# Mixer prologue: order of the gate-weight split and the first x transposes on the scalar and vector engines, with some tidying in the mixer and the expert stage

A Trainium2 kernel in raw Bass, reviewed for correctness before it was run.

## The reference

~~~python
import jax, jax.numpy as jnp
from jax import lax
import numpy as np
D_MODEL = 1024
BATCH = 1
SEQ = 2048
DEPTH = 1
D_MIX = D_MODEL
D_MLSTM = D_MIX // 2
D_CONV = D_MIX - D_MLSTM
N_MLSTM_HEADS = 4
HEAD_DIM = D_MLSTM // N_MLSTM_HEADS
CONV_WIDTH = 3
CHUNK = 128
N_EXPERTS = 16
N_GROUPS = 4
EXPERTS_PER_GROUP = N_EXPERTS // N_GROUPS
TOP_K = 2
D_FF_EXPERT = D_MODEL // 2
EXPERT_BLOCK = 128
LN_EPS = 1e-5
ALPHA = (2 * DEPTH) ** 0.25
BETA = (8 * DEPTH) ** -0.25
OFF_Q = 0
OFF_K = OFF_Q + D_MLSTM
OFF_V = OFF_K + D_MLSTM
OFF_O = OFF_V + D_MLSTM
OFF_I = OFF_O + D_MLSTM
OFF_F = OFF_I + N_MLSTM_HEADS
OFF_B = OFF_F + N_MLSTM_HEADS
OFF_C = OFF_B + D_CONV
OFF_X = OFF_C + D_CONV
P_IN = OFF_X + D_CONV
kernel_name = "hybrid_mlstm_shortconv_grouped_moe_deepnorm"
def layer_norm(x, g, b):
    xf = x.astype(jnp.float32)
    mu = xf.mean(-1, keepdims=True)
    var = jnp.square(xf - mu).mean(-1, keepdims=True)
    return ((xf - mu) * lax.rsqrt(var + LN_EPS) * g.astype(jnp.float32) + b.astype(jnp.float32)).astype(x.dtype)
def mlstm_cell(q, k, v, i_pre, f_pre):
    b, s, h, dh = q.shape
    nc = s // CHUNK
    f32 = jnp.float32
    def chunks(t):
        return t.astype(f32).reshape(b, nc, CHUNK, h, -1).transpose(0, 3, 1, 2, 4)
    q = chunks(q)
    k = chunks(k) * (dh ** -0.5)
    v = chunks(v)
    ig = chunks(i_pre[..., None])[..., 0]
    logf = jax.nn.log_sigmoid(chunks(f_pre[..., None])[..., 0])
    a = jnp.cumsum(logf, axis=-1)
    g = a[..., -1]
    w_end = g[..., None] - a + ig
    m_loc = w_end.max(-1)
    e_end = jnp.exp(w_end - m_loc[..., None])
    c_loc = jnp.einsum('bhcsk,bhcsv->bhckv', k * e_end[..., None], v)
    n_loc = jnp.einsum('bhcs,bhcsk->bhck', e_end, k)
    def step(carry, xs):
        c_prev, n_prev, m_prev = carry
        c_l, n_l, m_l, g_c = xs
        m_new = jnp.maximum(g_c + m_prev, m_l)
        s_prev = jnp.exp(g_c + m_prev - m_new)
        s_loc = jnp.exp(m_l - m_new)
        c_new = s_prev[..., None, None] * c_prev + s_loc[..., None, None] * c_l
        n_new = s_prev[..., None] * n_prev + s_loc[..., None] * n_l
        return (c_new, n_new, m_new), (c_prev, n_prev, m_prev)
    init = (jnp.zeros((b, h, dh, dh), f32), jnp.zeros((b, h, dh), f32), jnp.zeros((b, h), f32))
    xs = (jnp.moveaxis(c_loc, 2, 0), jnp.moveaxis(n_loc, 2, 0), jnp.moveaxis(m_loc, 2, 0), jnp.moveaxis(g, 2, 0))
    _, (c_st, n_st, m_st) = lax.scan(step, init, xs)
    c_st = jnp.moveaxis(c_st, 0, 2)
    n_st = jnp.moveaxis(n_st, 0, 2)
    m_st = jnp.moveaxis(m_st, 0, 2)
    causal = jnp.tril(jnp.ones((CHUNK, CHUNK), dtype=bool))
    log_d = jnp.where(causal, a[..., :, None] - a[..., None, :] + ig[..., None, :], -jnp.inf)
    log_inter = a + m_st[..., None]
    m_out = jnp.maximum(log_inter, log_d.max(-1))
    dmat = jnp.exp(log_d - m_out[..., None])
    s_qk = jnp.einsum('bhcjd,bhcsd->bhcjs', q, k) * dmat
    e_inter = jnp.exp(log_inter - m_out)
    num = jnp.einsum('bhcjs,bhcsv->bhcjv', s_qk, v) + e_inter[..., None] * jnp.einsum('bhcjk,bhckv->bhcjv', q, c_st)
    den = s_qk.sum(-1) + e_inter * jnp.einsum('bhcjk,bhck->bhcj', q, n_st)
    h_t = num / jnp.maximum(jnp.abs(den), jnp.exp(-m_out))[..., None]
    return h_t.transpose(0, 2, 3, 1, 4).reshape(b, s, h, dh)
def hybrid_mixer(x, w_in, b_in, conv_w, mh_g, w_out):
    b, s, _ = x.shape
    p = x @ w_in + b_in
    q = p[..., OFF_Q:OFF_K].reshape(b, s, N_MLSTM_HEADS, HEAD_DIM)
    k = p[..., OFF_K:OFF_V].reshape(b, s, N_MLSTM_HEADS, HEAD_DIM)
    v = p[..., OFF_V:OFF_O].reshape(b, s, N_MLSTM_HEADS, HEAD_DIM)
    o = p[..., OFF_O:OFF_I]
    i_pre = p[..., OFF_I:OFF_F]
    f_pre = p[..., OFF_F:OFF_B]
    h = mlstm_cell(q, k, v, i_pre, f_pre)
    mu = h.mean(-1, keepdims=True)
    var = jnp.square(h - mu).mean(-1, keepdims=True)
    h = (h - mu) * lax.rsqrt(var + LN_EPS) * mh_g.astype(jnp.float32).reshape(N_MLSTM_HEADS, HEAD_DIM)
    y_m = (jax.nn.sigmoid(o.astype(jnp.float32)) * h.reshape(b, s, D_MLSTM)).astype(x.dtype)
    gate_b = p[..., OFF_B:OFF_C]
    gate_c = p[..., OFF_C:OFF_X]
    xc = p[..., OFF_X:P_IN]
    u = gate_c * xc
    conv = lax.conv_general_dilated(u, conv_w[:, None, :].astype(u.dtype), window_strides=(1,),
                                    padding=[(CONV_WIDTH - 1, 0)], dimension_numbers=('NWC', 'WIO', 'NWC'),
                                    feature_group_count=D_CONV)
    y_c = gate_b * conv
    return jnp.concatenate([y_m, y_c], axis=-1) @ w_out
def grouped_moe(x, router_w, router_b, w_gate, w_up, w_down):
    b, s, d = x.shape
    n = b * s
    xf = x.reshape(n, d)
    probs = jax.nn.softmax((xf @ router_w).astype(jnp.float32) + router_b.astype(jnp.float32), axis=-1)
    pg = probs.reshape(n, N_GROUPS, EXPERTS_PER_GROUP)
    grp = jnp.argmax(lax.top_k(pg, TOP_K)[0].sum(-1), axis=-1)
    in_grp = jnp.take_along_axis(pg, grp[:, None, None], axis=1)[:, 0]
    top_p, top_local = lax.top_k(in_grp, TOP_K)
    expert_idx = grp[:, None] * EXPERTS_PER_GROUP + top_local
    gates = top_p / top_p.sum(-1, keepdims=True)
    flat_e = expert_idx.reshape(-1)
    order = jnp.argsort(flat_e)
    e_sorted = flat_e[order]
    tok_sorted = order // TOP_K
    gate_sorted = gates.reshape(-1)[order]
    counts = jnp.bincount(flat_e, length=N_EXPERTS)
    padded = (counts + EXPERT_BLOCK - 1) // EXPERT_BLOCK * EXPERT_BLOCK
    pad_end = jnp.cumsum(padded)
    pad_start = pad_end - padded
    start = jnp.cumsum(counts) - counts
    dest = pad_start[e_sorted] + (jnp.arange(n * TOP_K) - start[e_sorted])
    n_blocks = (n * TOP_K + EXPERT_BLOCK - 1) // EXPERT_BLOCK + N_EXPERTS
    buf = jnp.zeros((n_blocks * EXPERT_BLOCK, d), x.dtype).at[dest].set(xf[tok_sorted])
    block_expert = jnp.minimum(
        jnp.searchsorted(pad_end, jnp.arange(n_blocks) * EXPERT_BLOCK, side='right'), N_EXPERTS - 1)
    def expert_block(args):
        xb, e = args
        hdn = jax.nn.silu(xb @ w_gate[e]) * (xb @ w_up[e])
        return hdn @ w_down[e]
    y_buf = lax.map(expert_block, (buf.reshape(n_blocks, EXPERT_BLOCK, d), block_expert)).reshape(-1, d)
    y = y_buf[dest] * gate_sorted[:, None].astype(x.dtype)
    return jnp.zeros_like(xf).at[tok_sorted].add(y).reshape(b, s, d)
def setup_inputs(seed: int = 0) -> dict:
    key = jax.random.key(seed)
    ks = jax.random.split(key, 16)
    f32 = jnp.float32
    x = jax.random.normal(ks[0], (BATCH, SEQ, D_MODEL), f32)
    col_scale = jnp.ones((P_IN,), f32).at[OFF_V:OFF_O].set(BETA).at[OFF_X:P_IN].set(BETA)
    w_in = jax.random.normal(ks[1], (DEPTH, D_MODEL, P_IN), f32) * (D_MODEL ** -0.5) * col_scale
    b_in = (0.02 * jax.random.normal(ks[2], (DEPTH, P_IN), f32)).at[:, OFF_F:OFF_B].add(
        jnp.linspace(3.0, 6.0, N_MLSTM_HEADS, dtype=f32))
    conv_w = jax.random.normal(ks[3], (DEPTH, CONV_WIDTH, D_CONV), f32) * (CONV_WIDTH ** -0.5)
    mh_norm_g = 1.0 + 0.02 * jax.random.normal(ks[4], (DEPTH, D_MLSTM), f32)
    w_out = jax.random.normal(ks[5], (DEPTH, D_MIX, D_MODEL), f32) * (D_MIX ** -0.5) * BETA
    ln_mix_g = 1.0 + 0.02 * jax.random.normal(ks[6], (DEPTH, D_MODEL), f32)
    ln_mix_b = 0.02 * jax.random.normal(ks[7], (DEPTH, D_MODEL), f32)
    router_w = jax.random.normal(ks[8], (D_MODEL, N_EXPERTS), f32) * (D_MODEL ** -0.5)
    router_b = 0.01 * jax.random.normal(ks[9], (N_EXPERTS,), f32)
    w_gate = jax.random.normal(ks[10], (DEPTH, N_EXPERTS, D_MODEL, D_FF_EXPERT), f32) * (D_MODEL ** -0.5)
    w_up = jax.random.normal(ks[11], (DEPTH, N_EXPERTS, D_MODEL, D_FF_EXPERT), f32) * (D_MODEL ** -0.5)
    w_down = jax.random.normal(ks[12], (DEPTH, N_EXPERTS, D_FF_EXPERT, D_MODEL), f32) * (D_FF_EXPERT ** -0.5) * BETA
    ln_moe_g = 1.0 + 0.02 * jax.random.normal(ks[13], (DEPTH, D_MODEL), f32)
    ln_moe_b = 0.02 * jax.random.normal(ks[14], (DEPTH, D_MODEL), f32)
    return {"x": x, "w_in": w_in, "b_in": b_in, "conv_w": conv_w, "mh_norm_g": mh_norm_g, "w_out": w_out,
            "ln_mix_g": ln_mix_g, "ln_mix_b": ln_mix_b, "router_w": router_w, "router_b": router_b,
            "w_gate": w_gate, "w_up": w_up, "w_down": w_down, "ln_moe_g": ln_moe_g, "ln_moe_b": ln_moe_b}
def reference(x, w_in, b_in, conv_w, mh_norm_g, w_out, ln_mix_g, ln_mix_b, router_w, router_b,
              w_gate, w_up, w_down, ln_moe_g, ln_moe_b):
    for l in range(DEPTH):
        mix = hybrid_mixer(x, w_in[l], b_in[l], conv_w[l], mh_norm_g[l], w_out[l])
        x = layer_norm(ALPHA * x + mix, ln_mix_g[l], ln_mix_b[l])
        ffn = grouped_moe(x, router_w, router_b, w_gate[l], w_up[l], w_down[l])
        x = layer_norm(ALPHA * x + ffn, ln_moe_g[l], ln_moe_b[l])
    return x
_drawn_inputs = setup_inputs
def setup_inputs(seed=0):
    import zlib
    import numpy as np
    out = dict(_drawn_inputs(seed))
    spreads = {}
    factors = {'mh_norm_g': 3.752, 'ln_moe_g': 2.744, 'ln_moe_b': 2.873}
    for name, (base, spread) in spreads.items():
        noise = np.random.default_rng([zlib.crc32(name.encode()), seed]).standard_normal(out[name].shape)
        drawn = base * np.exp(spread * noise) if base else spread * noise
        out[name] = __import__('jax').numpy.asarray(drawn.astype(out[name].dtype))
    for name, factor in factors.items():
        out[name] = (out[name] * factor).astype(out[name].dtype)
    return out
~~~

## The kernel before

This version passed the check below.

Parts that the change does not touch are left out, as marked.

~~~python
import concourse.bass as bass
from concourse import mybir
from contextlib import ExitStack
P = 128
F32 = mybir.dt.float32
F32R = mybir.dt.float32r
BF16 = mybir.dt.bfloat16
I32 = mybir.dt.int32
ALU = mybir.AluOpType
ACT = mybir.ActivationFunctionType
AX_ = mybir.AxisListType
LN_EPS = 1e-5
BANK = 512
MASKED = -1e30
LOWEST = -3e38
EXP_AND_LN = 6
def tensors(nc, ctx, stage):
    def sb(name, shape, dt=F32):
        return ctx.enter_context(nc.sbuf_tensor(f"{stage}_{name}", shape, dt))
    def ps(name, shape, dt=F32):
        return ctx.enter_context(nc.psum_tensor(f"{stage}_{name}", shape, dt))
    def sem(name):
        return ctx.enter_context(nc.semaphore(f"{stage}_{name}"))
    return sb, ps, sem
def wait_apart(engine, carrier, sem, value):
    engine.wait_ge(sem, value)
    engine.sem_inc(carrier, 1)
class Order:
    def __init__(self, engine, sem, per_turn, before=0):
        self.engine, self.sem, self.per_turn, self.before, self.n = engine, sem, per_turn, before, 0
    def step(self, instruction):
# ... lines 32 to 35 left out
    def wait(self, turn=0):
        self.engine.wait_ge(*self.due(turn))
def mixer(nc, keep, x, w_in, b_in, conv_w, mh_g, w_out, ln_g, ln_b, x1_dram, acc_dram, alpha):
    S, D = x.shape
    DM = w_out.shape[0] // 2
    NH = 4
    DH = DM // NH
    TAPS = conv_w.shape[0]
    GT = BANK
    NG = S // GT
    NT = GT // P
    KC = D // P
    KH = KC // 2
    OFF_I = 4 * DM
    OFF_F = OFF_I + NH
    OFF_B = OFF_F + NH
    OFF_C = OFF_B + DM
    OFF_X = OFF_C + DM
    QB, KB, VB, OB, CB, XB, BB, OUT0, OUT1 = range(9)
    BLOCK_COL = {QB: 0, KB: DM, VB: 2 * DM, OB: 3 * DM, CB: OFF_C, XB: OFF_X, BB: OFF_B, OUT0: 0, OUT1: BANK}
    BY_CHANNEL = (QB, KB, CB, XB, BB)
    BY_ACT = (QB, CB)
    NB = 9
    ST = 2 * NB
    FULL = NB * NT
    N_ACT = len(BY_ACT) * NT
    N_DVE = FULL - N_ACT
    assert DH == P and D == 2 * BANK and DM == BANK and NT == NH and TAPS == 3
    W = DH + 1
    SLOT = {}
# ... lines 66 to 69 left out
    LAST_Y = 14
# ... lines 71 to 73 left out
    SIGMOID_STAGE = (8, 9, 11, 12)
    Y_CONV = 2 * BB + 1
# ... lines 76 to 82 left out
    with ctx:
# ... lines 84 to 89 left out
        GC = 32 + NH
# ... lines 91 to 94 left out
        V = sb("values", [P, NT, NH, W])
        OG = sb("o_gate", [P, NT, DM])
        CUR = keep.conv_or_residual
        CT = CUR[:, 0:NT * GT].rearrange("p (t n) -> p t n", t=NT)
        U = CUR[:, NT * GT:].rearrange("p (t n) -> p t n", t=NT)
        R = CUR[:, 0:NT * D].rearrange("p (t n) -> p t n", t=NT)
        lnb = keep.ln_bias
        halo = sb("u_halo", [P, NT, 2])
        XN = sb("x_rows", [P, 2, D])
        IG, FF, BR, CM = (sb(n, [NH, GT]) for n in ("row_i", "row_f", "row_b", "row_max"))
        MS = sb("row_m", [NH, NT + 1])
        GM = sb("row_g", [NH, NT])
        SPR = sb("row_decay", [NH, NT])
        ROWS = sb("rows", [P, GT])
        NAT = sb("columns", [P, NT, 4, NH])
        SPB = sb("decay", [P, NH, NT])
        DT = sb("decayed_scores", [P, NH, P])
        KE = sb("k_weighted", [P, NH, DH])
        YC = [a[:].rearrange("p h n -> p (h n)") for a in (DT, KE)]
        NU = sb("numerator", [P, NH, W])
        CS = sb("state", [P, NH, W])
# ... lines 116 to 187 left out
        N_CONSTS = (6 + TAPS + 2 + 4) * 16
# ... lines 189 to 197 left out
        def _(sp):
# ... lines 199 to 203 left out
            for t in range(NT):
                sp.dma_start(R[:, t], x[t * P:(t + 1) * P]).then_inc(first_x[t], 16)
            sp.dma_start(wgr[:], w_in[:, OFF_I:OFF_B].rearrange("(c p) n -> p c n", p=P)).then_inc(gates_w_in, 16)
            load_stage(0, 0, 0)
            for dst, off in ((bq, 0), (bk, DM), (bc_, OFF_C), (bx, OFF_X), (bb, OFF_B)):
# ... lines 209 to 220 left out
        POOL_TURN = 2 * NT
        @block.gpsimd
        def _(pool):
# ... lines 224 to 237 left out
            def loads(g):
                def load_next(t):
                    row = (g + 1) % NG * GT + t * P
                    pool.dma_start(XN[:, t % 2], x[bass.ds(row, P)]).then_inc(x_in[t % 2], 16)
                wait_apart(pool, pool_idle, xt_ps, g * NT + NT)
                for t in range(2):
                    load_next(t)
                wait_apart(pool, pool_idle, conv_done, (g + 1) * NT)
                for t in range(NT):
                    pool.dma_start(R[:, t], x[bass.ds(g * GT + t * P, P)]).then_inc(res_in[t], 16)
                for t in range(2, NT):
                    wait_apart(pool, pool_idle, xt_ps, g * NT + NT + t - 1)
                    load_next(t)
            with pool.Fori(0, NG - 1) as g:
                loads(g)
                for t in range(NT):
# ... lines 254 to 256 left out
                    row = g * GT + t * P
                    pool.dma_start(x1_dram[bass.ds(row, P)], R[:, t]).then_inc(x1_out, 16)
                wait_apart(pool, pool_idle, x1_out, (g + 1) * NT * 16)
                for t in range(NT):
                    own.step(pool.tensor_scalar(R[:, t], R[:, t], alpha, None, ALU.mult))
                    wait_apart(pool, pool_idle, *own.due(g))
                    pool.dma_start(acc_dram[bass.ds(g * GT + t * P, P)], R[:, t]).then_inc(xa_out, 16)
            assert own.n == POOL_TURN
            loads(NG - 1)
# ... lines 266 to 269 left out
        ACT_TURN = 1 + NT + 2 + 2 * NT
        @block.scalar
        def _(act):
# ... lines 273 to 282 left out
            def take(g, stage, tiles):
# ... lines 284 to 290 left out
                for t in tiles:
# ... lines 292 to 294 left out
                    else:
                        if t == 0:
                            act.wait_ge(xa_out, g * NT * 16)
                        act.activation(CT[:, t], acc[t][:], ACT.Identity, bias=bc_[:, t:t + 1]).then_inc(act_out, 1)
            def xt_tile(g, t, after):
                act.wait_ge(xt_ps, g * NT + t + 1 + after * NT)
                for k in range(2):
                    ins = act.activation(xTh[:, 4 * k:4 * k + 4, t * P:(t + 1) * P],
                                         aux[2 * (t % 2) + k][:].rearrange("p (c n) -> p c n", c=4), ACT.Copy)
                ins.then_inc(xt_h, 1)
            def sigmoid_o(g, t):
# ... lines 306 to 311 left out
            def extra(g, what, c):
                if what == "S1":
                    act.wait_ge(s1_ps, g * NT + c + 1)
                    for h in range(NH):
                        ins = act.activation(DT[:, h], aux[0][:, h * P:(h + 1) * P], ACT.Exp,
                                             bias=NAT[:, c, 3, h:h + 1])
                    ins.then_inc(dt_done, 1)
                if what == "Y" or (what == "S1" and c > 0):
                    cy = c if what == "Y" else c - 1
                    act.wait_ge(y_ps, g * NT + cy + 1)
                    a = aux[0] if what == "Y" else aux[3]
                    for h in range(NH):
                        ins = act.activation(yTh[:, h, cy * P:(cy + 1) * P], a[:, h * P:(h + 1) * P],
                                             ACT.Copy, scale=mhg[:, h:h + 1])
                    ins.then_inc(yh_done, 1)
                if what == "S2":
                    act.wait_ge(num_ps, g * NT + c + 1)
                    act.wait_ge(y_ps, g * NT + c)
                    for h in range(NH):
                        o = (h % 2) * W
                        ins = act.activation(NU[:, h], aux[2 + h // 2][:, o:o + W], ACT.Copy,
                                             scale=NAT[:, c, 0, h:h + 1])
                    ins.then_inc(inter_done, 1)
                    act.wait_ge(var_done, g * NT + c + 1)
                    own.step(act.activation(rstd[:], mv[:, :, 1], ACT.Ln, bias=eps[:, 0:1]))
                    own.wait(g)
                    act.activation(rstd[:], rstd[:], ACT.Exp, scale=-0.5).then_inc(rs_done, 1)
                if what == "X":
                    xt_tile(g, c, 1)
            act.add_instruction(mybir.InstLoadActFuncSet(name=nc.get_next_instruction_name(), ins=[], outs=[],
                                                         act_func_set_id=EXP_AND_LN))
            act.wait_ge(consts_made, 8)
            for t in range(NT):
                xt_tile(0, t, 0)
            act.wait_ge(gates_w_in, 16)
            act.wait_ge(gates_w_split, 2)
            act.activation(gates_h[:, :, 0:NH], wgr[:, :, 0:NH], ACT.Copy)
            act.activation(gates_h[:, :, 32:], wgr[:, :, NH:], ACT.Copy).then_inc(gates_w_split, 1)
            split_stage(0, 0, 0)
            act.wait_ge(dve_consts, 1)
            act.wait_ge(consts_in, N_CONSTS)
            with act.Fori(0, NG) as g:
                for stage in range(ST):
                    if stage == LAST_Y:
                        extra(g, "Y", NT - 1)
                    split_stage(g, (stage + 1) % ST, (stage + 1) // ST)
                    if stage == 0:
                        act.wait_ge(f_neg, g + 1)
                        own.step(act.activation(CM[:], CM[:], ACT.Exp))
                        own.wait(g)
                        act.activation(CM[:], CM[:], ACT.Ln, bias=1.0).then_inc(f_log, 1)
                    if stage == 2:
                        act.wait_ge(exps_in, g + 1)
                        act.activation(ROWS[0:NH], ROWS[0:NH], ACT.Exp)
                        act.activation(ROWS[32:32 + NH], ROWS[32:32 + NH], ACT.Exp, scale=-1.0)
                        act.activation(ROWS[64:64 + NH], ROWS[64:64 + NH], ACT.Exp)
                        act.activation(SPR[:], SPR[:], ACT.Exp).then_inc(rows_done, 1)
                    if stage in SIGMOID_STAGE[1:]:
                        sigmoid_o(g, SIGMOID_STAGE.index(stage))
                    if (stage, 0) in SLOT and stage != LAST_Y:
                        extra(g, *SLOT[(stage, 0)])
                    if stage == SIGMOID_STAGE[0]:
                        sigmoid_o(g, 0)
                    early = 0 if stage == Y_CONV else NT - 1
                    take(g, stage, range(early))
                    for t in range(1, NT):
                        if (stage, t) in SLOT and stage != LAST_Y:
                            extra(g, *SLOT[(stage, t)])
                    take(g, stage, range(early, NT))
                act.wait_ge(lvar_done, g + 1)
                own.step(act.activation(lrs[:], lmv[:, :, 1], ACT.Ln, bias=eps[:, 0:1]))
                own.wait(g)
                own.step(act.activation(lrs[:], lrs[:], ACT.Exp, scale=-0.5))
                own.wait(g)
                for t in range(NT):
                    act.wait_ge(ln_gained, g * NT + t + 1)
                    act.activation(R[:, t], R[:, t], ACT.Copy, scale=lrs[:, t:t + 1]).then_inc(ln_done, 1)
            assert own.n == ACT_TURN, own.n
        DVE_TURN = 58
        DVE_BEFORE = 0
        @block.vector
        def _(dve):
            own = Order(dve, dve_own, DVE_TURN, DVE_BEFORE)
            def split_stage(g, stage, after):
                n = g * ST + stage + after * ST
                dve.wait_ge(split_h, n + 1)
                dve.tensor_tensor(wl[:, stage % 2], raw[:, stage % 2], wh[:, stage % 2].bitcast(F32),
                                  ALU.subtract).then_inc(split_l, 1)
            def take(g, stage, tiles):
                b = stage // 2
                if stage % 2 == 0 or b in BY_ACT:
                    return
                for t in tiles:
                    dve.wait_ge(acc_full, g * FULL + b * NT + t + 1)
                    a = acc[t][:]
                    ah = acc[t][:].rearrange("p (h n) -> p h n", h=NH)
                    if b == KB:
                        dve.tensor_scalar(kT[:, t], a, bk[:, t:t + 1], DH ** -0.5, ALU.add, ALU.mult)\
                           .then_inc(dve_out, 1)
                    elif b == VB:
                        dve.tensor_tensor(V[:, t, :, 0:DH], ah, bv[:].rearrange("p (h n) -> p h n", h=NH),
                                          ALU.add).then_inc(dve_out, 1)
                    elif b == OB:
                        dve.tensor_tensor(OG[:, t], a, bo[:], ALU.add).then_inc(dve_out, 1)
# ... lines 416 to 450 left out
            def y_conv_low(g, t):
                dve.wait_ge(ych_done, g * NT + t + 1)
                dve.tensor_tensor(yTl[:, NH + t], YC[t % 2], yTh[:, NH + t].bitcast(F32), ALU.subtract)\
                   .then_inc(conv_done, 1)
            def xt_tile(g, t, after):
                dve.wait_ge(xt_h, g * NT + t + 1 + after * NT)
                for k in range(2):
# ... lines 458 to 461 left out
            def extra(g, what, c):
# ... lines 463 to 479 left out
                if what == "S2":
# ... lines 481 to 504 left out
                    for h in range(NH):
                        ins = dve.tensor_scalar(NU[:, h, 0:DH], NU[:, h, 0:DH], mv[:, h, 0:1], rstd[:, h:h + 1],
                                                ALU.subtract, ALU.mult)
                    own.step(ins)
                    own.wait(g)
                    dve.wait_ge(o_gate, g * NT + c + 1)
                    dve.tensor_tensor(NU[:, :, 0:DH], NU[:, :, 0:DH], OG[:, c].rearrange("p (h n) -> p h n", h=NH),
                                      ALU.mult).then_inc(y_done, 1)
                if what == "S3":
                    dve.wait_ge(cl_ps, g * NT + c + 1)
                    for h in range(NH):
                        o = (h % 2) * W
                        ins = dve.scalar_tensor_tensor(out=CS[:, h], in0=CS[:, h], scalar=SPB[:, h, c:c + 1],
                                                       in1=aux[2 + h // 2][:, o:o + W], op0=ALU.mult, op1=ALU.add)
                    ins.then_inc(state_done, 1)
                if what == "X":
                    xt_tile(g, c, 1)
            for t in (wgh, wgl):
                dve.memset(t[:].bitcast(F32), 0.0).then_inc(gates_w_split, 1)
            dve.memset(zrow[:], 0.0)
            dve.memset(eps[:], LN_EPS)
            dve.memset(halo[:], 0.0)
            dve.memset(CS[:], 0.0)
            dve.memset(ROWS[:], 0.0)
            dve.memset(MS[:], 0.0)
            dve.memset(V[:, :, :, DH:], 1.0).then_inc(dve_consts, 1)
            for t in range(NT):
                xt_tile(0, t, 0)
            dve.wait_ge(gates_w_split, 3)
            dve.tensor_tensor(gates_l[:, :, 0:NH], wgr[:, :, 0:NH], gates_h[:, :, 0:NH].bitcast(F32), ALU.subtract)
            dve.tensor_tensor(gates_l[:, :, 32:], wgr[:, :, NH:], gates_h[:, :, 32:].bitcast(F32), ALU.subtract).then_inc(gates_w_split, 1)
            split_stage(0, 0, 0)
            dve.wait_ge(dve_consts, 1)
            dve.wait_ge(consts_in, N_CONSTS)
            with dve.Fori(0, NG) as g:
                for stage in range(ST):
                    if stage == LAST_Y:
                        extra(g, "Y", NT - 1)
                    split_stage(g, (stage + 1) % ST, (stage + 1) // ST)
                    if stage == 0:
                        dve.wait_ge(gates_ps, g + 1)
                        dve.tensor_scalar(IG[:], aux[0][0:NH], bi[:, 0:1], None, ALU.add)
                        own.step(dve.tensor_scalar(FF[:], aux[0][32:32 + NH], bf[:, 0:1], None, ALU.add))
                        own.wait(g)
                        dve.scalar_tensor_tensor(out=CM[:], in0=FF[:], scalar=-1.0, in1=FF[:], op0=ALU.mult,
                                                 op1=ALU.min).then_inc(f_neg, 1)
                    if stage == 1:
                        dve.wait_ge(f_log, g + 1)
                        own.step(dve.scalar_tensor_tensor(out=FF[:], in0=FF[:], scalar=0.0, in1=CM[:], op0=ALU.min,
                                                          op1=ALU.subtract))
                        own.wait(g)
                        for c in range(NT):
                            s = slice(c * P, (c + 1) * P)
                            ins = dve.tensor_tensor_scan(FF[:, s], FF[:, s], zrow[:], 0.0, ALU.add, ALU.add)
                        own.step(ins)
                        own.wait(g)
                        own.step(dve.tensor_tensor(BR[:], IG[:], FF[:], ALU.subtract))
                        own.wait(g)
                        for c in range(NT):
                            s = slice(c * P, (c + 1) * P)
                            ins = dve.tensor_tensor_scan(CM[:, s], BR[:, s], zrow[:], LOWEST, ALU.max, ALU.add)
                        own.step(ins)
# ... lines 567 to 575 left out
                        own.step(dve.tensor_tensor(cm3, cm3, before, ALU.max))
                        own.step(dve.tensor_tensor(GM[:], last, MS[:, 1:], ALU.subtract))
                        own.wait(g)
                        dve.tensor_tensor(ROWS[0:NH].rearrange("h (c n) -> h c n", c=NT), before, cm3, ALU.subtract)
                        dve.tensor_tensor(ROWS[32:32 + NH], FF[:], CM[:], ALU.add)
                        dve.tensor_tensor(ROWS[64:64 + NH].rearrange("h (c n) -> h c n", c=NT),
# ... lines 582 to 615 left out
                for t in range(NT):
                    dve.scalar_tensor_tensor(out=R[:, t], in0=R[:, t], scalar=lmv[:, t, 0:1], in1=lng[:],
                                             op0=ALU.subtract, op1=ALU.mult).then_inc(ln_gained, 1)
            assert own.n == DVE_TURN, own.n
        @block.tensor
        def _(pe):
            def three(out, ah, al, bh, bl, first, last):
                pe.matmul(out, ah, bh, start=first, stop=False)
                pe.matmul(out, ah, bl, start=False, stop=False)
                return pe.matmul(out, al, bh, start=False, stop=last)
            def tile(g, stage, t):
# ... lines 627 to 645 left out
                elif t == NT - 1:
                    ins.then_inc(stage_used, 1)
            def xt_tile(g, t, after):
                n = g * NT + t + after * NT
                if after:
# ... lines 651 to 665 left out
            def extra(g, what, c):
                cols = slice(c * P, (c + 1) * P)
                if what == "S1":
                    if c == 0:
                        pe.wait_ge(nat_done, g + 1)
                    else:
# ... lines 672 to 674 left out
                        for h in range(NH):
                            ins = pe.transpose(aux[3][:, h * P:(h + 1) * P], NU[:, h, 0:DH], ident[:])
                        ins.then_inc(y_ps, 1)
                    for h in range(NH):
                        pe.matmul(aux[0][:, h * P:(h + 1) * P], identb[:], mask[:], start=True, stop=False)
                        pe.matmul(aux[0][:, h * P:(h + 1) * P], sel[:, h], IG[:, cols], start=False, stop=True)
                    for h in range(NH):
                        pe.matmul(aux[1][:, h * P:(h + 1) * P], kT[:, h, cols], qT[:, h, cols], start=True, stop=True)
                    for h in range(NH):
                        ins = pe.transpose(aux[2][:, h * P:(h + 1) * P], kT[:, h, cols], ident[:])
                    ins.then_inc(s1_ps, 1)
                if what == "S2":
# ... lines 687 to 689 left out
                    for h in range(NH):
                        o = (h % 2) * W
                        pe.matmul(aux[h // 2][:, o:o + W], DT[:, h], V[:, c, h], start=True, stop=True)
                    for h in range(NH):
                        o = (h % 2) * W
                        ins = pe.matmul(aux[2 + h // 2][:, o:o + W], qT[:, h, cols], CS[:, h], start=True, stop=True)
                    ins.then_inc(num_ps, 1)
                if what == "S3":
                    pe.wait_ge(num_done, g * NT + c + 1)
                    for h in range(NH):
                        o = (h % 2) * W
                        ins = pe.matmul(aux[2 + h // 2][:, o:o + W], KE[:, h], V[:, c, h], start=True, stop=True)
                    ins.then_inc(cl_ps, 1)
                if what == "Y":
                    pe.wait_ge(y_done, g * NT + c + 1)
                    for h in range(NH):
                        ins = pe.transpose(aux[0][:, h * P:(h + 1) * P], NU[:, h, 0:DH], ident[:])
                    ins.then_inc(y_ps, 1)
                if what == "X":
                    xt_tile(g, c, 1)
            pe.wait_ge(consts_made, 8)
            for t in range(NT):
                xt_tile(0, t, 0)
            pe.wait_ge(dve_consts, 1)
            pe.wait_ge(gates_w_split, 4)
            with pe.Fori(0, NG) as g:
                pe.wait_ge(xt_done, g * NT + NT)
                for k in range(KC):
                    ins = three(aux[0][:], wgh[:, k * GC:k * GC + P], wgl[:, k * GC:k * GC + P], xTh[:, k], xTl[:, k], k == 0, k == KC - 1)
                ins.then_inc(gates_ps, 1)
                for stage in range(ST):
                    pe.wait_ge(split_l, g * ST + stage + 1)
                    if stage == 4:
                        pe.wait_ge(rows_done, g + 1)
                        for c in range(NT):
                            pe.transpose(aux[3][:, c * P:(c + 1) * P], ROWS[:, c * P:(c + 1) * P], ident[:])
                        for h in range(NH):
                            ins = pe.matmul(aux[1][:, h * NT:(h + 1) * NT], sel[:, h], SPR[:], start=True, stop=True)
                        ins.then_inc(nat_ps, 1)
                    if stage == LAST_Y + 1:
                        pe.wait_ge(conv_done, (g + 1) * NT)
                    if stage == LAST_Y:
                        pe.wait_ge(yl_done, g * NT + NT - 1)
                    for t in range(NT):
                        if stage == LAST_Y and t == NT - 1:
                            pe.wait_ge(yl_done, g * NT + NT)
                        tile(g, stage, t)
                        if (stage, t) in SLOT:
                            extra(g, *SLOT[(stage, t)])
def route(nc, keep, x1_dram, acc_dram, router_w, router_b, w_gate, w_up, w_down, n_groups, alpha):
    S, D = x1_dram.shape
    NE = router_w.shape[1]
    PG = NE // n_groups
    NT = S // P
    KC = D // P
    NBW = keep.gather.shape[1]
    TOP = 2
    PAIR = 2 * P
    NP = S // PAIR
    MB = KC * PAIR // BANK
    ctx = ExitStack()
    with ctx:
        sb, ps, sem = tensors(nc, ctx, "route")
        X = sb("x1_rows", [P, 4, D])
        AX = sb("alpha_x1", [P, 4, D])
        XTh, XTl = (sb(n, [P, 2, KC, PAIR], F32R) for n in ("x1T_high", "x1T_low"))
        RW = sb("router_w", [P, KC, NE])
        RWh, RWl = (sb(n, [P, KC, P], F32R) for n in ("router_w_high", "router_w_low"))
        RB = sb("router_b", [NE, 1])
        LT = sb("logitsT", [NE, S])
        LG = sb("logits", [P, NT * NE])
        rows = sb("per_token", [P, 10, NT])
        HI, LO = (sb(n, [P, NT * n_groups, 2]) for n in ("pair_high", "pair_low"))
# ... lines 763 to 769 left out
        LOH = sb("slot_one_hot", [P, TOP * NT, P])
        RH = sb("block_one_hot", [P, TOP * NT, 2, NBW])
        BE = sb("block_over", [1, NBW, NE])
# ... lines 773 to 814 left out
        def _(sp):
# ... lines 816 to 821 left out
            with sp.Fori(1, NT // 4 - 1) as q:
                for t in range(4):
                    sp.wait_ge(t_ps, q * (2 * MB) + (t // 2 - 1) * MB)
                    sp.dma_start(X[:, t], x1_dram[bass.ds(q * 4 * P + t * P, P)]).then_inc(x_in[t], 16)
            sp.wait_ge(late_out, 4 * 16)
            for t in range(4):
# ... lines 828 to 835 left out
        def _(pool):
# ... lines 837 to 839 left out
            for t in range(4):
                pool.tensor_tensor(late[:, t], late[:, t], keep.ln_bias[:], ALU.add).then_inc(late_done, 1)
                pool.wait_ge(late_done, t + 1)
                row = S - (4 - t) * P
                pool.dma_start(x1_dram[row:row + P], late[:, t]).then_inc(late_out, 16)
            pool.memset(zero[:], 0.0).then_inc(made, 1)
            own = Order(pool, pool_sem, 0)
# ... lines 847 to 868 left out
        def _(act):
# ... lines 870 to 881 left out
            for t in range(4):
# ... lines 883 to 885 left out
                row = S - (4 - t) * P
                act.dma_start(acc_dram[row:row + P], AX[:, t]).then_inc(ax_out, 16)
            act.wait_ge(ax_out, 4 * 16)
        @block.tensor
# ... lines 890 to 937 left out
        def _(dve):
# ... lines 939 to 943 left out
            dve.wait_ge(rw_high, 1)
            dve.tensor_tensor(RWl[:, :, 0:NE], RW[:], RWh[:, :, 0:NE].bitcast(F32), ALU.subtract).then_inc(rw_low, 1)
            def low(p, k):
                for m in range(MB):
                    dve.wait_ge(t_hi, p * MB + m + 1)
                    sl = (slice(None), k, slice(2 * m, 2 * m + 2))
                    dve.tensor_tensor(XTl[sl], pt[m][:].rearrange("p (c n) -> p c n", c=2), XTh[sl].bitcast(F32),
                                      ALU.subtract).then_inc(t_lo, 1)
            def take(p):
                dve.wait_ge(l_ps, p + 1)
# ... lines 954 to 974 left out
            do(dve.tensor_reduce(mx, raw_lg, AX_.X, ALU.max))
            dve.tensor_tensor(lg, raw_lg, spread(mx, NT, NE), ALU.subtract).then_inc(centred, 1)
            dve.wait_ge(expd, 1)
            do(dve.tensor_reduce(sm, lg, AX_.X, ALU.add))
# ... lines 979 to 1073 left out
def load_part(engine, keep, part, w_gate, w_up, w_down, sem):
    D, F = w_gate.shape[1], w_gate.shape[2]
    half = D // 2
    for k in range(2):
# ... lines 1078 to 1080 left out
        else:
            src = w_down[:, 2 * k * P:2 * (k + 1) * P, :].rearrange("a (c p) n -> p (a c) n", p=P)
            dst = keep.raw[:, D // (2 * P) + k]
        engine.dma_start(dst, src).then_inc(sem, 16)
def experts(nc, keep, x1_dram, acc_dram, w_gate, w_up, w_down):
    D = x1_dram.shape[1]
    NE, _, F = w_gate.shape
    KC = D // P
    FC = F // P
    NBLK = keep.gather.shape[1] - 2
    NGU, NDN = KC // 2, FC // 2
    NPAIR = NGU + NDN
    assert F == BANK and D == 2 * BANK and NBLK % 2 == 1
    ctx = ExitStack()
    with ctx:
# ... lines 1096 to 1098 left out
        X = sb("x_rows", [P, 2, D])
        xTh, xTl = (sb(n, [P, 2, KC, P], F32R) for n in ("xT_high", "xT_low"))
        sig = sb("sigmoid", [P, F])
        hid = sb("hidden", [P, F])
        hTh, hTl = (sb(n, [P, FC, P], F32R) for n in ("hiddenT_high", "hiddenT_low"))
        Y = sb("y_rows", [P, 2, D])
        gi, si = (sb(n, [P, 2], I32) for n in ("gather_index", "scatter_index"))
        pg, pu = ps("gate_psum", [P, BANK]), ps("up_psum", [P, BANK])
        py = [ps(f"y_psum{k}", [P, BANK]) for k in range(2)]
        px = [ps(f"xT_psum{k}", [P, BANK]) for k in range(2)]
        ph = ps("hiddenT_psum", [P, BANK])
        raw_in = [sem(f"w_raw_in{k}") for k in range(3)]
        gu_h, gu_l = sem("gate_up_high_ready"), sem("gate_up_low_ready")
        dn_h, dn_l = sem("down_high_ready"), sem("down_low_ready")
        gu_used, dn_used = sem("gate_up_used"), sem("down_used")
        x_in = [sem(f"x_rows_in{k}") for k in range(2)]
        x_ps, xh_done, xl_done = sem("xT_in_psum"), sem("xT_high_ready"), sem("xT_low_ready")
        sig_done, hid_done = sem("sigmoid_ready"), sem("hidden_ready")
        ht_ps, hh_done, hl_done = sem("hiddenT_in_psum"), sem("hiddenT_high_ready"), sem("hiddenT_low_ready")
        y_act, y_dve = sem("y_first_half"), sem("y_second_half")
        added, y_free = sem("y_added"), sem("y_slot_free")
        other_in, first_ready, last_index = sem("other_first_in"), sem("first_weights_in"), sem("last_index_ready")
        dve_own, pool_own, pool_idle = sem("dve_own"), sem("pool_own"), sem("pool_wait_carrier")
        def entry(engine, row, b):
            return engine.value_load(keep.table[0:1, row, bass.ds(b, 1)], min_val=0, max_val=(NE - 1, 1, NE, NE, 1, NBLK // 2)[row])
        def last_block(engine):
            return 2 * entry(engine, 5, 0)
        block = ctx.enter_context(nc.Block())
        @block.sync
        def _(sp):
            def views(e):
                return [w[bass.ds(e, 1)] for w in (w_gate, w_up, w_down)]
            sp.wait_ge(keep.first_in, 6 * 16)
            e = entry(sp, 0, 0)
            with sp.If(e):
                for part in range(3):
                    load_part(sp, keep, part, *views(e), other_in)
                sp.wait_ge(other_in, 6 * 16)
            sp.sem_inc(first_ready, 1)
            with sp.Fori(1, NBLK) as b:
                fresh = entry(sp, 1, b)
                with sp.If(fresh):
                    e, n, before = entry(sp, 0, b), entry(sp, 2, b), entry(sp, 3, b)
                    for part in range(3):
                        if part < 2:
                            sp.wait_ge(gu_l, before * NGU + (part + 1) * 2)
# ... lines 1145 to 1148 left out
        def _(pool):
            POOL_TURN = 4
            own = Order(pool, pool_own, POOL_TURN, 3)
            def gather(b, k):
                pool.indirect_dma_start(out=X[:, k], out_offset=None, in_=x1_dram,
                                        in_offset=bass.IndirectOffsetOnAxis(ap=gi[:, k:k + 1], axis=0))\
                    .then_inc(x_in[k], 16)
            def scatter(k):
                pool.indirect_dma_start(out=acc_dram, out_offset=bass.IndirectOffsetOnAxis(ap=si[:, k:k + 1], axis=0),
                                        in_=Y[:, k], in_offset=None, compute_op=ALU.add).then_inc(added, 16)
            for k in range(2):
# ... lines 1160 to 1185 left out
            wait_apart(pool, y_free, added, last * 16)
            pool.tensor_copy(si[:, 0:1], keep.scatter[:, bass.ds(last, 1)]).then_inc(last_index, 1)
            pool.wait_ge(last_index, 1)
            wait_apart(pool, pool_idle, y_act, last + 1)
# ... lines 1190 to 1196 left out
        def _(act):
# ... lines 1198 to 1221 left out
            def y_half(b, k):
                act.wait_ge(dn_used, (b + 1) * NDN)
                act.wait_ge(y_free, b)
                act.activation(Y[:, k, 0:BANK], py[0][:], ACT.Copy,
                               scale=keep.gate[:, bass.ds(b, 1)]).then_inc(y_act, 1)
            def hT_high(b):
                act.wait_ge(ht_ps, b + 1)
# ... lines 1229 to 1259 left out
        def _(dve):
            DVE_TURN = 2
# ... lines 1262 to 1278 left out
            def hidden(b, turn):
# ... lines 1280 to 1283 left out
                if turn is None:
                    ins.then_inc(dve_own, 1)
                    dve.wait_ge(dve_own, 1)
                else:
                    own.step(ins)
# ... lines 1289 to 1295 left out
            def hT_low(b):
                dve.wait_ge(hh_done, b + 1)
                dve.tensor_tensor(hTl[:], ph[:].rearrange("p (c n) -> p c n", c=FC), hTh[:].bitcast(F32),
                                  ALU.subtract).then_inc(hl_done, 1)
            split(0, range(2))
            x_low(0, 0)
# ... lines 1302 to 1330 left out
        def _(pe):
            def three(out, ah, al, bh, bl, first, last):
                pe.matmul(out, ah, bh, start=first, stop=False)
                pe.matmul(out, ah, bl, start=False, stop=False)
# ... lines 1335 to 1392 left out
def final_norm(nc, acc_dram, ln_g, ln_b, out):
    S, D = out.shape
    TT = 2
    SL = 4
    TURNS = S // (TT * P)
    assert TURNS % SL == 0
    ctx = ExitStack()
    with ctx:
        sb, ps, sem = tensors(nc, ctx, "norm")
        R = sb("rows", [P, SL, TT, D])
        O = sb("normed", [P, SL, TT, D])
# ... lines 1404 to 1417 left out
        def _(sp):
            def load(turn):
                for k in range(TT):
                    if turn >= SL:
                        sp.wait_ge(n_done, (turn - SL) * TT + k + 1)
                    row = (turn * TT + k) * P
                    sp.dma_start(R[:, turn % SL, k], acc_dram[row:row + P]).then_inc(r_in[turn % SL][k], 16)
            def store(turn):
                for k in range(TT):
                    sp.wait_ge(o_done, turn * TT + k + 1)
                    row = (turn * TT + k) * P
                    sp.dma_start(out[row:row + P], O[:, turn % SL, k]).then_inc(stored[turn % SL], 16)
            load(0)
            for v, dst in ((ln_g, lng), (ln_b, lnb)):
# ... lines 1432 to 1465 left out
        def _(dve):
            def variances(turn, s, use):
                for k in range(TT):
                    dve.wait_ge(r_in[s][k], (use + 1) * 16)
                    for h in range(2):
                        ins = dve.bn_stats(stats[:, s, k, h], R[:, s, k, h * BANK:(h + 1) * BANK])
                ins.then_inc(dve_own, 1)
                wait_apart(dve, dve_idle, dve_own, turn + 1)
                for k in range(TT):
                    ins = dve.bn_aggr(mv[:, s, k], stats[:, s, k])
# ... lines 1476 to 1501 left out
def hybrid_layer(nc, x, w_in, b_in, conv_w, mh_g, w_out, ln_mix_g, ln_mix_b, router_w, router_b,
                 w_gate, w_up, w_down, ln_moe_g, ln_moe_b, out, alpha, n_groups):
    S, D = x.shape
    NE = router_w.shape[1]
    most = (2 * S + NE * (P - 1)) // P
    x1_dram = nc.dram_tensor("x1", [S, D], F32, kind="Internal").ap()
    acc_dram = nc.dram_tensor("gathered", [S + P, D], F32, kind="Internal").ap()
# ... lines 1509 to 1525 left out
_STACKED = ("w_in", "b_in", "conv_w", "mh_norm_g", "w_out", "ln_mix_g", "ln_mix_b")
_SHARED = ("router_w", "router_b")
_EXPERT = ("w_gate", "w_up", "w_down", "ln_moe_g", "ln_moe_b")
N_EXPERT_GROUPS = 4
def kernel(**inputs):
# ... lines 1531 to 1539 left out
    for name in ("x",) + _STACKED + _SHARED + _EXPERT:
# ... lines 1541 to 1545 left out
        args.append(nc.dram_tensor(f"in_{name}", a.shape, _mybir.dt.from_np(a.dtype), kind="ExternalInput").ap())
    out = nc.dram_tensor("out_x", x.shape[1:], _mybir.dt.from_np(x.dtype), kind="ExternalOutput").ap()
# ... lines 1548 to 1551 left out
~~~

## The change

The gate weights arrive shortly after the first rows of x, so ScalarE and VectorE now evacuate two of the four transposed tiles of group 0, split the gate weights into high and low parts, and then take the other two tiles. The gate split fills time in which these engines would wait for later x tiles, and the gate matmul can start as soon as the last tile is ready. The remaining edits remove a constant that was zero, name a column slice and a table bound, and break long lines.

~~~diff
--- before.py
+++ after.py
@@ -340,14 +340,16 @@
                     xt_tile(g, c, 1)
             act.add_instruction(mybir.InstLoadActFuncSet(name=nc.get_next_instruction_name(), ins=[], outs=[],
                                                          act_func_set_id=EXP_AND_LN))
             act.wait_ge(consts_made, 8)
-            for t in range(NT):
+            for t in range(NT // 2):
                 xt_tile(0, t, 0)
             act.wait_ge(gates_w_in, 16)
             act.wait_ge(gates_w_split, 2)
             act.activation(gates_h[:, :, 0:NH], wgr[:, :, 0:NH], ACT.Copy)
             act.activation(gates_h[:, :, 32:], wgr[:, :, NH:], ACT.Copy).then_inc(gates_w_split, 1)
+            for t in range(NT // 2, NT):
+                xt_tile(0, t, 0)
             split_stage(0, 0, 0)
             act.wait_ge(dve_consts, 1)
             act.wait_ge(consts_in, N_CONSTS)
             with act.Fori(0, NG) as g:
@@ -387,12 +389,11 @@
                     act.wait_ge(ln_gained, g * NT + t + 1)
                     act.activation(R[:, t], R[:, t], ACT.Copy, scale=lrs[:, t:t + 1]).then_inc(ln_done, 1)
             assert own.n == ACT_TURN, own.n
         DVE_TURN = 58
-        DVE_BEFORE = 0
         @block.vector
         def _(dve):
-            own = Order(dve, dve_own, DVE_TURN, DVE_BEFORE)
+            own = Order(dve, dve_own, DVE_TURN)
             def split_stage(g, stage, after):
                 n = g * ST + stage + after * ST
                 dve.wait_ge(split_h, n + 1)
                 dve.tensor_tensor(wl[:, stage % 2], raw[:, stage % 2], wh[:, stage % 2].bitcast(F32),
@@ -527,13 +528,16 @@
             dve.memset(CS[:], 0.0)
             dve.memset(ROWS[:], 0.0)
             dve.memset(MS[:], 0.0)
             dve.memset(V[:, :, :, DH:], 1.0).then_inc(dve_consts, 1)
-            for t in range(NT):
+            for t in range(NT // 2):
                 xt_tile(0, t, 0)
             dve.wait_ge(gates_w_split, 3)
             dve.tensor_tensor(gates_l[:, :, 0:NH], wgr[:, :, 0:NH], gates_h[:, :, 0:NH].bitcast(F32), ALU.subtract)
-            dve.tensor_tensor(gates_l[:, :, 32:], wgr[:, :, NH:], gates_h[:, :, 32:].bitcast(F32), ALU.subtract).then_inc(gates_w_split, 1)
+            dve.tensor_tensor(gates_l[:, :, 32:], wgr[:, :, NH:], gates_h[:, :, 32:].bitcast(F32),
+                              ALU.subtract).then_inc(gates_w_split, 1)
+            for t in range(NT // 2, NT):
+                xt_tile(0, t, 0)
             split_stage(0, 0, 0)
             dve.wait_ge(dve_consts, 1)
             dve.wait_ge(consts_in, N_CONSTS)
             with dve.Fori(0, NG) as g:
@@ -714,9 +718,10 @@
             pe.wait_ge(gates_w_split, 4)
             with pe.Fori(0, NG) as g:
                 pe.wait_ge(xt_done, g * NT + NT)
                 for k in range(KC):
-                    ins = three(aux[0][:], wgh[:, k * GC:k * GC + P], wgl[:, k * GC:k * GC + P], xTh[:, k], xTl[:, k], k == 0, k == KC - 1)
+                    cols = slice(k * GC, k * GC + P)
+                    ins = three(aux[0][:], wgh[:, cols], wgl[:, cols], xTh[:, k], xTl[:, k], k == 0, k == KC - 1)
                 ins.then_inc(gates_ps, 1)
                 for stage in range(ST):
                     pe.wait_ge(split_l, g * ST + stage + 1)
                     if stage == 4:
@@ -1119,9 +1124,10 @@
         added, y_free = sem("y_added"), sem("y_slot_free")
         other_in, first_ready, last_index = sem("other_first_in"), sem("first_weights_in"), sem("last_index_ready")
         dve_own, pool_own, pool_idle = sem("dve_own"), sem("pool_own"), sem("pool_wait_carrier")
         def entry(engine, row, b):
-            return engine.value_load(keep.table[0:1, row, bass.ds(b, 1)], min_val=0, max_val=(NE - 1, 1, NE, NE, 1, NBLK // 2)[row])
+            most = (NE - 1, 1, NE, NE, 1, NBLK // 2)[row]
+            return engine.value_load(keep.table[0:1, row, bass.ds(b, 1)], min_val=0, max_val=most)
         def last_block(engine):
             return 2 * entry(engine, 5, 0)
         block = ctx.enter_context(nc.Block())
         @block.sync
~~~

## The check

The check is the build for the chip, then a run in the instruction-level simulator with its race detector on. The run must end, and the outputs must be finite and agree with the reference within bounds. The ways it can end:

A. it passes
B. a data race: two accesses to the same memory (SBUF, PSUM or DRAM) that nothing orders, a PSUM bank conflict among them
C. a semaphore race: a wait that different increments can meet, or an increment or clear that is not ordered with a wait and can change what the wait sees
D. deadlock or hang: instructions wait on each other for ever, whether the build finds the cycle, the simulator stops, or the run times out
E. NaN or inf turns up in an output or on the way
F. wrong values: finite, but they differ from the reference by more than the check allows
G. a read of memory that was never written or still holds another tile's data, or an access out of bounds
H. the build refuses the kernel: no space, an operand or instruction that the hardware rules do not allow, or a check of the builder such as low-precision accumulation
I. the chip stops the program with an error

## The review, before the run

**Deadlock in the prologue.** This is the largest risk, because a wait on `gates_w_split` now stands between tiles 1 and 2 on two engines, and on ScalarE one on `gates_w_in` too.

- VectorE starts with two memsets, each adding 1 to `gates_w_split`, before any wait. ScalarE's `act.wait_ge(gates_w_split, 2)` therefore depends on nothing later.
- `gates_w_in` comes from the SP queue. The `wgr` load is issued right after the four x loads, and no wait is visible between them.
- Tiles 0 and 1 need `xt_ps` 1 and 2 on ScalarE and `xt_h` 1 and 2 on VectorE. Both engines run them before the gate split.
- Tiles 2 and 3 reuse `aux[2 * (t % 2) + k]`, so TensorE needs tiles 0 and 1 drained first. VectorE drains them before it stops at `dve.wait_ge(gates_w_split, 3)`.
- ScalarE raises the count to 3 without needing tile 2. VectorE raises it to 4, and both then take tiles 2 and 3.
- TensorE waits for `gates_w_split` 4 only after issuing all four transposes, and neither engine needs the gate matmul to get there. The graph has no cycle.

**Lost ordering.** Previously, a count of 4 on `gates_w_split` implied that all four tiles were drained. Now it implies only two. The gate matmul reads all of `xTh[:, k]` and `xTl[:, k]` and overwrites `aux[0]`, which tile 2 used.

That is covered by `pe.wait_ge(xt_done, g * NT + NT)`, which is 4 at g = 0. The VectorE subtract of tile 3 follows that of tile 2 and waits for `xt_h` 4, so ScalarE's reads and writes are covered too. No other visible wait names `gates_w_split`.

**Gate buffers.**
- `wgh` and `wgl` are zeroed on VectorE. ScalarE writes `gates_h` after count 2.
- VectorE writes `gates_l` after count 3, which includes its own memsets. The Trainium skill's VectorE page says that program order alone does not make a same-engine read-after-write safe; this wait also orders the overlapping writes by semaphore.
- VectorE reads `wgr` after ScalarE has seen `gates_w_in` 16 and incremented. If `wgr` shares storage with something later, the earlier reads only widen the margin.

**Semaphore counts.** `gates_w_split` receives 2 + 1 + 1 = 4, as before. Each waited value can be reached by one set of increments only. `xt_h` and `xt_done` still advance once per tile in tile order, so `xt_tile(g, c, 1)` inside the loop keeps its offsets.

**PSUM banks.** The gate split touches only SBUF. For each tile ScalarE reads its pair of banks, then VectorE reads them after `xt_h`. ScalarE's next tile is on the other pair, and returning to the first pair needs a new `xt_ps`. The Trainium skill's PSUM page makes read against read on one bank and quadrant an error, and this chain still prevents it.

**Other users of the first rows.** TensorE reads `R` for the transposes. Pool's `loads(0)` waits for `xt_ps` 4 before filling `XN`, and for `conv_done` before reloading `R`. Neither depends on the position of the gate split.

**Tidying.**
- `Order(dve, dve_own, DVE_TURN)` uses the default `before=0`, equal to the removed constant. No remaining use of `DVE_BEFORE` is visible.
- `cols = slice(k * GC, k * GC + P)` gives the same columns. `extra` has its own local `cols`, so that closure does not capture the new one.
- `most` in `entry` is local and selects the same tuple element.

**Numerics.** The visible edits leave every operand, dtype and accumulation order as it was. Expert selection sees the same values.

**Least trust.** The omitted body of TensorE's `xt_tile` deserves the least trust, specifically its reuse wait for tiles 2 and 3. Any such wait that tiles 0 and 1 can satisfy is still satisfied before the gate split. A hidden use of `DVE_BEFORE`, or an outer `cols`, would be the only build risk.

Chances: A 95%, B 1.5%, C 0.5%, D 1.5%, E 0.2%, F 0.3%, G 0.3%, H 0.6%, I 0.1%.

Forecast: A

## The result

The version passed the check.

## Which parts matter

Each of these was run through the same check:

- the change without its part at lines 344 to 344 (from `for t in range(NT):`) of the kernel before: failed with a data race ("RaceCondition: Single-core race (core 0) / WRITE(mix_xT_high) without proper synchronization with prior op WRITE(mix_xT_high) which is Activation instruction #5, but this WRITE is only synchronized with Activation instructions through #4. / Prior Instruction I-350 : ACT Activation wait:S[mix_xT_in_psum]>=3 out=[dt.float32r@mix_xT_high_set+256:[[4096, 128], [512, 4], [1, 128]]] in=[dt.float32@mix_aux0_set:[[512, 128], [1, 512]], 0, 1, 0] func=ActivationFunctionType.Copy ")
- the change without its part at lines 350 to 350 (from `split_stage(0, 0, 0)`) of the kernel before: deadlocked ("DeadlockException: Deadlock detected! / simulate(): machine quiescent with 46 timeline(s) still parked — deadlock: /   core 0 I-1435: parked on DeviceAcquire { device: Engine { engine: PE, component: WAIT_STAGE }, role: OTHER, parts: DeviceParts { mask: 65535, mode: 0 } }")
- the change without its part at lines 535 to 535 (from `dve.tensor_tensor(gates_l[:, :, 32:], wgr[:, :, NH:], gates_h[:, :, 32`) of the kernel before: deadlocked ("DeadlockException: Deadlock detected! / simulate(): machine quiescent with 43 timeline(s) still parked — deadlock: /   core 0 I-1435: parked on DeviceAcquire { device: Engine { engine: PE, component: WAIT_STAGE }, role: OTHER, parts: DeviceParts { mask: 65535, mode: 0 } }")

## Why

The change splits one loop of four tiles into two loops of two, on ScalarE and on VectorE, with the gate split between. It holds because each tile is still taken exactly once, in order, on both engines, and because no wait now placed earlier needs something that comes after it.

**Each tile once.** With `NT = 4`, `range(NT // 2)` gives tiles 0 and 1, and `range(NT // 2, NT)` gives 2 and 3. The runs show three ways to break this.

- The ScalarE loop left at `range(NT)` with the second loop present takes tiles 2 and 3 twice. The race names the earlier write: `mix_xT_high_set+256` is column 2 × 128 and the wait is `S[mix_xT_in_psum]>=3`, so it is tile 2. With two activations per tile, tile 2's first is the fifth. The repeat's `act.wait_ge(xt_ps, g * NT + t + 1 + after * NT)` asks for the same 3, so it orders nothing new, and the later write is "only synchronized with Activation instructions through #4".
- Without ScalarE's second loop, `xt_h` stops at 2. VectorE waits for 3 at tile 2, ahead of its main loop. ScalarE stops at the latest at `act.wait_ge(f_neg, g + 1)` in its first trip. VectorE issues that increment only inside its loop, behind the tile wait. The run deadlocked.
- Without the part that holds VectorE's second loop, VectorE never takes tiles 2 and 3 in its prologue and goes on to `dve.wait_ge(gates_ps, g + 1)`. TensorE stands before the gate matmul at `pe.wait_ge(xt_done, g * NT + NT)`, which is 4 in the first trip. The matmul that raises `gates_ps` follows that wait, and VectorE's next tiles follow its own. The run deadlocked. Both deadlock messages list a parked PE instruction with the same id, I-1435, but neither names a semaphore.

**The new waits.** `act.wait_ge(gates_w_split, 2)` is met by VectorE's two memsets, which precede every VectorE wait. ScalarE's next increment makes 3, which releases VectorE's `dve.wait_ge(gates_w_split, 3)`. VectorE makes 4. TensorE asks for 4 only after its `xt_tile` calls for all four tiles. None of these increments needs tile 2 or 3. A wait on ScalarE for 4 here would close a cycle with VectorE's wait for 3 (not run).

**Weaker meaning of the count.** Before, VectorE reached 4 after its instructions for all four tiles. Now it does so after two. The gate matmul reads `xTh[:, k]` and `xTl[:, k]` whole and overwrites `aux[0]`, which tile 2 used. The wait for `xt_done` 4 covers this, provided VectorE raises `xt_done` at the end of each tile. Had TensorE relied on the gate count alone, that matmul could have met tiles still in flight (not run).

**Tidying.** `before` defaults to 0, the value of the removed constant. `cols` and `most` give the same slice and bound. The build and the run accept them.

**Not settled.** TensorE's reuse wait for tiles 2 and 3 and the line that raises `xt_done` are left out. The race text, synchronised through #4, fits a wait on tiles 0 and 1 but does not prove it. VectorE's shortened first loop and the tidying have no run of their own. No timing is shown, so any gain is not run.

## On a chip

A simulator pass leaves open whether the new order saves time on a chip, since no timing is shown. Freedom from bank collisions there rests on the same chain of `xt_ps`, `xt_h` and `xt_done` waits in the code; the Trainium skill's PSUM page says the hardware does not arbitrate two engines on one bank and quadrant but raises an error.

## The review in hindsight

The forecast was right. Two steps decided it. One was the walk through `gates_w_split` (2, then 3, then 4), showing that no increment needs tile 2 or 3. The other was noticing that a count of 4 had come to imply two drained tiles instead of four, and closing that with `pe.wait_ge(xt_done, g * NT + NT)`.

The sentence that `xt_h` and `xt_done` "still advance once per tile in tile order" is the property that all three failing runs break. It was stated in one line without writing out the two ranges or saying what a repeated or dropped tile would do. The conclusion was still correct, and the 95% was justified by the lines in view.

## What to carry to other kernels

When a loop is cut in two so that other work fits between, check that the halves cover each index exactly once on every engine that shares its semaphores. Here a repeated tile raced, because its wait was already met, and a dropped tile left a counter short and deadlocked. Also ask which later waits had leaned on the old order: a count that used to come after all the work may now come after half of it, and another wait must then cover the rest.
